# A change to a kernel

A Trainium2 kernel in raw Bass. Each change is traced through the code before it is run; then its result is given, and at the end why.

## The inputs

From the reference program:

~~~python
D_MODEL = 1024
BATCH = 1
SEQ = 512
DEPTH = 2
HEAD_DIM = 64
N_A_LAYERS = DEPTH // 2
N_B_LAYERS = DEPTH - N_A_LAYERS
MEM_LEN = 256
MEM_HEADS = 4
MEM_W = MEM_HEADS * HEAD_DIM
CONV_W = D_MODEL - MEM_W
CONV_K = 31
NSA_HEADS = (D_MODEL - MEM_W) // HEAD_DIM
NSA_W = NSA_HEADS * HEAD_DIM
NSA_KV_GROUPS = 2
HEADS_PER_GROUP = NSA_HEADS // NSA_KV_GROUPS
CMP_L = 32
CMP_STRIDE = 16
CMP_HID = 256
SEL_L = 64
N_SEL = 16
WIN = 512
Q_BLOCK = 128
D_FF = 4 * D_MODEL
KV_W = 6 * NSA_KV_GROUPS * HEAD_DIM
A_IN_W = 2 * CONV_W + MEM_W
B_IN_W = NSA_W + MEM_W + 3 * NSA_HEADS
DEPTH_2 = 1
RWKV_HEADS = 8
RWKV_WIDTH = RWKV_HEADS * HEAD_DIM
ATT_Q_HEADS = 8
ATT_KV_HEADS = 2
ATT_GROUP = ATT_Q_HEADS // ATT_KV_HEADS
ATT_WIDTH = ATT_Q_HEADS * HEAD_DIM
KV_WIDTH = ATT_KV_HEADS * HEAD_DIM
WINDOW = 128
BLOCK = 128
DECAY_LORA = 32
ICLR_LORA = 32
GATE_LORA = 96
D_FF_2 = 2816
N_BRANCH = 2
RMS_EPS = 1e-6
GN_EPS = 64e-5
ATT_COLS = ATT_WIDTH + 2 * KV_WIDTH
DEPTH_3 = 1
CHUNK = 64
def setup_inputs(seed=0):
    out = dict(first_inputs(seed))
    for name, value in second_inputs(seed + 1).items():
        if name != "x":
            out[name + "_2"] = value
    for name, value in third_inputs(seed + 2).items():
        if name != "x":
            out[name + "_3"] = value
    return out
def setup_inputs(seed=0):
    import zlib
    import numpy as np
    out = dict(_drawn_inputs(seed))
    spreads = {}
    factors = {'b_gate_b': 8.0, 'cmp_pe_k': 3.62, 'b_ada_3': 4.495, 'ssm_d_3': 5.839, 'b_glu_3': 6.192}
    for name, (base, spread) in spreads.items():
        noise = np.random.default_rng([zlib.crc32(name.encode()), seed]).standard_normal(out[name].shape)
        drawn = base * np.exp(spread * noise) if base else spread * noise
        out[name] = __import__('jax').numpy.asarray(drawn.astype(out[name].dtype))
    for name, factor in factors.items():
        out[name] = (out[name] * factor).astype(out[name].dtype)
    return out
~~~

## The kernel

This version passes the check below. Parts that the changes do not touch are left out, as marked.

~~~python
from contextlib import ExitStack
from typing import Callable, NamedTuple
import numpy as np
import concourse.bass as bass
from concourse import mybir
F = mybir.dt.float32
R = mybir.dt.float32r
I32 = mybir.dt.int32
ALU = mybir.AluOpType
ACT = mybir.ActivationFunctionType
AX = mybir.AxisListType
MUL, ADD, SUB, MAX, MIN = ALU.mult, ALU.add, ALU.subtract, ALU.max, ALU.min
class Clock:
    draft = True
    def __init__(self, sem, by=1):
        self.sem, self.by, self.n, self.of = sem, by, 0, {}
        self.named = set()
    def up(self, *name):
        self.n += self.by
        if name:
            self.mark(*name)
        return self.sem, self.by
    def mark(self, *name):
        assert name not in self.named, name
        self.named.add(name)
        self.of[name] = self.n
    def at(self, *name):
        return self.sem, (self.of.get(name, 0) if Clock.draft else self.of[name])
    def now(self):
        return self.sem, self.n
    def restart(self):
        self.n, self.named = 0, set()
class Ring:
    def __init__(self, tiles, former=None, at=0):
        self.former, self.at = former, at
        self.tiles, self.keys, self.n, self.given, self.slot = tiles, [], 0, {}, {}
    def take(self, *key):
        i, m = self.n, len(self.tiles)
        self.n += 1
        if Clock.draft:
            self.keys.append(key)
            self.slot[key] = self.tiles[i % m]
        assert self.keys[i] == key
        free = (None, 0) if i < m else self.given.get(self.keys[i - m], (None, 0))
        if i < m and self.former:
            free = self.former.last_of(self.at + i)
        assert Clock.draft or i < m or free[1], self.keys[i - m]
# ... lines 48 to 53 stand in the diff
    def of(self, *key):
        return self.slot.get(key, self.tiles[0]) if Clock.draft else self.slot[key]
    def give(self, clock, *key):
        up = clock.up(*key)
        self.given[key] = clock.now()
        return up
    def also(self, clock, *key):
        self.given[key] = clock.now()
# ... lines 62 to 64 left out
    def then_inc(self, sem, by):
        return self
# ... lines 67 to 70 left out
    def wait_ge(self, sem, v):
        if v > self.met.get(id(sem), 0):
            self.met[id(sem)] = v
            if self.eng is not None:
                self.eng.wait_ge(sem, v)
# ... lines 76 to 78 left out
    def mm(self, out, lhsT, rhs, start, stop):
        if self.eng is None:
            return IDLE
        return self.eng.matmul(out, lhsT, rhs, start=start, stop=stop, skip_group_check=True)
# ... lines 83 to 88 left out
    def f(self, out, src, func, bias=None, scale=1.0, accum=None):
        if self.eng is None:
            return IDLE
        kw = {} if accum is None else {"accum_out": accum}
        if bias is not None:
            kw["bias"] = bias
        return self.eng.activation(out, src, func, scale=scale, **kw)
class Vec(Seq):
    def tt(self, out, a, b, op):
        return IDLE if self.eng is None else self.eng.tensor_tensor(out, a, b, op)
# ... lines 99 to 106 left out
    def red(self, out, src, op, negate=False):
        if self.eng is None:
            return IDLE
        return self.eng.tensor_reduce(out, src, AX.X, op, negate=True) if negate else \
# ... lines 111 to 129 left out
def run(gen):
    for _ in gen:
        pass
class Next(NamedTuple):
    name: str
    gain: Callable
# ... lines 136 to 142 stand in the diff
        sem = lambda name: ctx.enter_context(nc.semaphore(name))
        self.P, self.C, self.D, self.G = Clock(sem("pe")), Clock(sem("act")), Clock(sem("dve")), Clock(sem("pool"))
        banks = [ctx.enter_context(nc.psum_tensor(f"bank{i}", [128, 512], F)) for i in range(8)]
        self.ps, self.po = Ring(banks[0:6]), Ring(banks[6:8])
# ... lines 147 to 150 left out
        self.raw = [sb(f"raw{i}", [128, 2048]) for i in range(self.NRAW)]
        self.lent_base = -(-nc.sbuf_base // 32) * 32
        self.whi = [sb(f"whi{i}", [128, 2048], R) for i in range(self.NSPL)]
        self.wlo = [sb(f"wlo{i}", [128, 2048], R) for i in range(self.NSPL)]
# ... lines 155 to 163 left out
        self.scr = Ring([sb(f"scr{i}", [128, 512]) for i in range(3)])
        self.sq = Ring([sb(f"sq{i}", [128, 512]) for i in range(2)])
        self.mods, self.mc, self.macc = sb("mods", [128, 48]), sb("mc", [128, 8]), sb("macc", [128, 512])
        self.act_base = -(-nc.sbuf_base // 32) * 32
        self.ah, self.al = sb("ah", [128, 8, 512], R), sb("al", [128, 8, 512], R)
        self.stage_base = -(-nc.sbuf_base // 32) * 32
        self.raw_in = [Clock(sem(f"raw_in{i}"), 16) for i in range(self.NRAW)]
        self.x_in = [Clock(sem(f"x_in{k}"), 16) for k in range(8)]
        self.small_in = {n: Clock(sem(f"in_{n}"), 16) for n in ("cst", "masks", "mem", "w2k", "w2v", "ssm")}
        self.gate_out = [Clock(sem(f"gate_out{i}"), 16) for i in range(2)]
        self.gate_in = [Clock(sem(f"gate_in{i}"), 16) for i in range(2)]
        self.u_in = [Clock(sem(f"u_in{i}"), 16) for i in range(2)]
        self.tab_out = {n: Clock(sem(f"tab_{n}"), 16) for n in ("zero", "XT", "TM", "WC")}
        self.stored = Clock(sem("stored"), 16)
        self.clocks = [self.P, self.C, self.D, self.G, *self.raw_in, *self.x_in, *self.small_in.values(),
                       *self.gate_out, *self.gate_in, *self.u_in, *self.tab_out.values(), self.stored]
# ... lines 180 to 186 stand in the diff
        return (ctx or self.ctx).enter_context(self.nc.sbuf_tensor(f"{name}_{self.n}", shape, dt))
    def tiles_at(self, base, end, shapes, rounded=()):
        out, o = {}, 0
        for n, shape in shapes.items():
            self.n += 1
            out[n] = self.nc.alloc_sbuf_tensor_at(f"{n}_{self.n}", [128, *shape], R if n in rounded else F,
                                                  offset=base + o)
            o += -(-4 * int(np.prod(shape)) // 32) * 32
        assert base + o <= end, base + o - end
        return out
# ... lines 197 to 203 left out
    def p(self, name, j=0, n=1):
        o, _ = PAR[name]
        return self.par[:, o + j:o + j + n]
# ... lines 207 to 213 stand in the diff
        if Clock.draft:
            self.loads.append((kind, src, kt, nw, after, gain))
        return i, self.raw[i % self.NRAW][:, 0:kt * nw].rearrange("p (k n) -> p k n", k=kt)
    def slab(self, W, r0, kt, c0, nw, after=None, gain=None):
        src = W[r0:r0 + kt * 128, c0:c0 + nw].rearrange("(k p) n -> p k n", p=128)
# ... lines 219 to 228 stand in the diff
            if other is not own and (banks or own is not self.P):
# ... lines 230 to 232 left out
    def sync(self, s):
        for i, (kind, src, kt, nw, after, gain) in enumerate(self.loads):
            slot = i % self.NRAW
# ... lines 236 to 243 left out
            s.dma(dst, src).then_inc(*self.raw_in[slot].up(i))
        for k in range(8):
            s.wait_ge(*self.C.at("y", k))
# ... lines 247 to 266 stand in the diff
                    g.tt(w, w, gain(k).unsqueeze(2).to_broadcast([128, 4, nw]), MUL).then_inc(*G.up())
                g.wait_ge(*G.now())
            for c in range(0, m, 1024):
                s = slice(c, min(c + 1024, m))
                g.ts(hi[:, s], raw[:, s], 1.0, MUL, 0.0, ADD).then_inc(*G.up())
            g.wait_ge(*G.now())
# ... lines 273 to 278 left out
    def lin(self, e, name, W, r0, kt, cols, act, ready=None, staggered=True, after=None,
            between=None, gain=None, start=0, behind=None, ahead=None, held=None, unread=0):
        P = self.P
        per = 2048 // (kt * 128) if kt in (1, 2, 4, 8) else 2
        n = start
        while n < len(cols):
# ... lines 285 to 287 left out
            hi, lo, split = self.slab(W, r0, kt, cols[n], 128 * m, (lambda n=n: held(n)) if held else after, gain)
# ... lines 289 to 316 left out
    def lin_opening(self, e, parts, act, high, low, order=range(8), unread=0):
        P, rows, slabs = self.P, [], []
        for name, n0, W, cols in parts:
            hi, lo, split = self.slab(W, 0, 8, cols[0], 128 * len(cols))
# ... lines 321 to 326 left out
        for k in order:
            ah, al = act(k)
            e.wait_ge(*high(k))
            for name, n, bank, hi, lo, s, split in rows:
                e.wait_ge(*split)
                e.mm(bank[:, :], hi[:, k, s], ah, k == order[0], False)
                e.mm(bank[:, :], lo[:, k, s], ah, False, False)
            e.wait_ge(*low(k))
            for name, n, bank, hi, lo, s, split in rows:
                t = e.mm(bank[:, :], hi[:, k, s], al, False, k == order[-1])
# ... lines 337 to 343 stand in the diff
        banks = []
        for t in range(nt):
# ... lines 346 to 349 left out
        for k0 in range(0, kt, step):
            hi, lo, split = self.slab(W, r0 + 128 * k0, step, c0, nw, after, gain)
# ... lines 352 to 356 left out
            for k, t in order:
                ah, al = act(k0 + k, t)
# ... lines 359 to 374 left out
        bank, free = self.ps.take(name, "sum")
# ... lines 376 to 380 left out
    def squares_pe(self, e, name, kt, n, unread=0):
        bank, free = self.ps.take(name, "sum")
# ... lines 383 to 398 left out
    def root_act(self, a, name, n, d, eps, after, ring=None):
# ... lines 400 to 423 left out
    def running_sum_pe(self, e, name, after, ring=None):
        bank, free = (ring or self.ps).take(name, "sum")
# ... lines 426 to 428 left out
    def roots_pe(self, e, name, after, by_token, ring=None):
# ... lines 430 to 485 left out
    def scaled_dve(self, d, name, x, gain, kt, n, hi, lo, free, bias=None, amid=None):
        D = self.D
# ... lines 488 to 507 left out
    def high_act(self, a, name, kt, n, hi, free, bias=None, amid=None):
# ... lines 509 to 518 left out
    def headnorm_roots_act(self, a, name, src, nt, ready, ss, sq, scale=1.0 / 64, eps=None):
        C = self.C
# ... lines 521 to 538 left out
        D = self.D
# ... lines 540 to 560 left out
        return dict(p=[self.sb("p", [128, 512], F, sc) for _ in range(self.NP)],
                    pt=[self.sb("pt", [128, 512], F, sc) for _ in range(self.NT - 2)] + self.sq.tiles,
                    st=self.sb("st", [128, self.NSM, 4, 2], F, sc))
    def small_of(self, T, i, n=1):
        t = T["st"][:, i // 2 % self.NSM, :, :]
        return [t[:, c, i % 2:i % 2 + n] for c in range(4)]
    def stream(self, e, bank, n, cols=None):
        for _ in range(n):
# ... lines 569 to 571 left out
        bank, free = self.nsa_b.take(name, "cs", qi)
# ... lines 573 to 580 left out
        bank, free = self.nsa_t.take(name, "cs turned", qi)
# ... lines 582 to 595 left out
        D, nm = self.D, self.cmp_s[:, 0, :]
        bank = self.nsa_b.of(name, "cs", qi)[:, 0:384].rearrange("p (h n) -> p h n", h=12)
        d.wait_ge(*self.P.at(name, "cs", qi))
        d.red(nm, bank, MAX, negate=True).then_inc(*D.up())
# ... lines 600 to 603 left out
        D = self.D
# ... lines 605 to 619 left out
    def attention_pe(self, e, name, units, T, ready, streams={}, blocks=0, lag=0, rings=None):
        P, (sr, tr) = self.P, rings or (self.ps, self.ps)
# ... lines 622 to 679 left out
        for free in (*sr.last(4), *tr.last(2)) if rings else ():
            e.wait_ge(*free)
    def attention_act(self, a, name, units, T, out, blocks=0, lag=0, rings=None):
        C, (sr, tr) = self.C, rings or (self.ps, self.ps)
# ... lines 684 to 713 left out
    def attention_dve(self, d, name, units, T, out=None, between=None, blocks=0, lag=0, rings=None):
        D, (sr, tr) = self.D, rings or (self.ps, self.ps)
# ... lines 716 to 798 left out
                        h1=[sb("h1", [128, 2, 64], F, s2) for _ in range(2)],
# ... lines 800 to 821 left out
            return dict(hh=self.sb("hh", [128, 2, 4, 512], R, sc), hl=self.sb("hl", [128, 2, 4, 512], R, sc),
                        gt=[self.sb("gt", [128, 512], F, sc) for _ in range(4)])
# ... lines 824 to 856 left out
        P, C, D = self.P, self.C, self.D
        banks = []
# ... lines 859 to 872 left out
        bank, free = self.ps.take("cv", j)
# ... lines 874 to 902 left out
        D, last = self.D, [None, None]
        banks = [self.po.of("taps", i) for i in range(2)]
# ... lines 905 to 937 left out
        bank, free = self.po.take("xin", "opening")
# ... lines 939 to 943 left out
    def conformer_pe(self, e):
        P, C, D = self.P, self.C, self.D
        W, A = self.A["a_w_in"][0], self.A
# ... lines 947 to 998 left out
        P, C, D = self.P, self.C, self.D
# ... lines 1000 to 1101 left out
        P, C, D = self.P, self.C, self.D
# ... lines 1103 to 1200 left out
    def residual_dve(self, d, name, scale, nxt=None, squares=True):
# ... lines 1202 to 1211 left out
        i, self.ada_n = self.ada_n, self.ada_n + 1
# ... lines 1213 to 1219 left out
        bank, free = self.ps.take("ada", n)
# ... lines 1221 to 1225 left out
    def ada_dve(self, d):
        D = self.D
        i, self.ada_d = self.ada_d, self.ada_d + 1
# ... lines 1229 to 1231 left out
        if part < 2:
# ... lines 1233 to 1237 left out
            for k in range(4):
# ... lines 1239 to 1244 left out
                t.then_inc(*(D.up() if k < 3 else D.up("ada part", n, part)))
            self.raw_free[r] = D.now()
            return
# ... lines 1248 to 1257 stand in the diff
                             for kind, W in (("gate", gate), ("value", up))])
                    continue
                for kind, W in (("gate", gate), ("value", up)):
                    if W is not None:
                        later = (lambda: [normed(3 if opening else 7)]) if g or (gate and p0) else None
                        cols = [W[1] + 128 * c for c in groups[g][p0:p0 + 2]]
                        self.lin(e, (name, kind, g, p0), W[0], 0, 8, cols, self.xact, normed,
                                 between=None if g or p0 or (gate and kind == "value") else between, after=later,
                                 unread=5 if g == p0 == 0 and name in ("mlp0", "mlp1", "ffn2") and W is (gate or up) else 0)
        def second(g):
            u, end = g % 2, last and g == len(groups) - 1
            self.lin(e, (name, "down", g), down, 512 * g, len(groups[g]), [128 * n for n in range(8)],
                     lambda k: (T["hh"][:, u, k, :], T["hl"][:, u, k, :]),
                     lambda k: self.D.at(name, "h", g, k), False,
                     behind=(lambda n: self.sums_behind_pe(e, last, n)) if end else None)
        for g in range(len(groups) + 1):
            if g < len(groups):
                first(g)
                if g == len(groups) - 1:
                    self.P.mark("used", name)
                if ada:
                    self.ada_pe(e)
            if g:
                second(g - 1)
                if ada and g < len(groups):
                    self.ada_pe(e)
    def relu_act(self, a, name, T, g, p0):
        for i in range(p0, p0 + 2):
            gt = T["gt"][i][:, :]
# ... lines 1287 to 1292 left out
    def relu_dve(self, d, name, T, g, p0):
        for i in range(p0, p0 + 2):
# ... lines 1295 to 1298 left out
            d.stt(T["gt"][i][:, :], self.ps.of(*key)[:, :], 0.0, self.rb[:, :], MAX, MUL).then_inc(
                *self.ps.give(self.D, *key))
            self.D.mark(name, "relu", g, i)
        for i in range(p0, p0 + 2):
# ... lines 1303 to 1309 stand in the diff
            if rooted:
                a.wait_ge(*D.at(name, "rooted", g, i))
                a.f(gt, gt, ACT.Silu).then_inc(*C.up(name, "silu", g, i))
            else:
                a.wait_ge(*P.at(*key))
                if g:
# ... lines 1316 to 1328 stand in the diff
                key = ((name, "gate", g, p0), i - p0)
                d.wait_ge(*P.at(*key))
                if g:
                    d.wait_ge(*D.at(name, "made", g - 1, i))
                d.tt(T["gt"][i][:, :], self.ps.of(*key)[:, :], self.rb[:, :], MUL).then_inc(*self.ps.give(D, *key))
                D.mark(name, "rooted", g, i)
        for i in pair:
            s, free = self.scr.take(name, "h", g, i)
            key = ((name, "value", g, p0), i - p0)
            d.wait_ge(*free)
            d.wait_ge(*P.at(*key))
            d.wait_ge(*C.at(name, "silu", g, i))
            d.tt(s[:, :], T["gt"][i][:, :], self.ps.of(*key)[:, :], MUL).then_inc(*self.ps.give(D, *key))
            if rooted:
# ... lines 1343 to 1357 stand in the diff
                else:
                    self.relu_act(a, name, T, g, p0)
        if squares:
            self.sums_act_in_psum(a, name, len(groups) - 1, nxt)
    def sums_act_in_psum(self, a, name, g, nxt):
        C = self.C
# ... lines 1364 to 1378 left out
    def sums_dve_in_psum(self, d, name, g, n, nxt):
        C, D = self.C, self.D
        def low(k):
# ... lines 1382 to 1386 left out
        def square(k):
# ... lines 1388 to 1390 left out
            if k > 1:
                d.wait_ge(*D.at(name, "xsq", k - 1))
            d.tt(self.rb[:, :], self.rb[:, :], self.sq.of(name, "xsq", k)[:, :], ADD).then_inc(
# ... lines 1394 to 1398 left out
                    square(k)
# ... lines 1400 to 1410 stand in the diff
                    else:
                        self.relu_dve(d, name, T, g, p0)
                    if turns:
                        turns(g)
                if ada:
                    self.ada_dve(d)
            if g:
                end = g == len(groups)
                if end:
                    D.mark(name, "rb free")
                for n in range(8):
                    key = ((name, "down", g - 1), n)
                    d.wait_ge(*P.at(*key))
                    d.wait_ge(*D.at(name, "sum", g - 2, n) if g > 1 else (None, 0))
                    bank = self.ps.of(*key)
                    if end and squares:
                        add(d, n, bank, bank[:, :]).then_inc(*D.up(name, "x", n))
                        self.sums_dve_in_psum(d, name, g - 1, n, nxt)
# ... lines 1429 to 1436 stand in the diff
                    self.ada_dve(d)
# ... lines 1438 to 1442 left out
    def relu_mlp_act(self, a, l, nxt, last=None):
# ... lines 1444 to 1449 left out
    def relu_mlp_dve(self, d, l, nxt, amid=None):
        name = f"mlp{l}"
        self.roots_dve(d, f"n{name}", False)
        add = lambda d, n, bank, out: d.tt(out, self.x[:, n, :], bank[:, :], ADD)
        self.mlp_dve(d, name, False, 32, self.mlp1_t[l], add, True, True, True, nxt, amid=amid)
# ... lines 1455 to 1470 left out
        P, T, banks = self.P, self.cmp_t, []
# ... lines 1472 to 1487 left out
        P, C, T = self.P, self.C, self.cmp_t
        bank, free = self.ps.take(name, "cmp")
# ... lines 1490 to 1502 left out
        P, D = self.P, self.D
        bank, free = self.ps.take("cmpk", "keys")
# ... lines 1505 to 1520 left out
        C, kb = self.C, self.cmp_t["kb"]
# ... lines 1522 to 1532 left out
        P, C, D = self.P, self.C, self.D
# ... lines 1534 to 1539 left out
        P, C = self.P, self.C
        a.wait_ge(*P.at("cmpk", "keys"))
        src = self.ps.of("cmpk", "keys")[:, 0:64].rearrange("p (g n) -> p g n", g=2)[:, :, 0:31]
# ... lines 1543 to 1553 left out
        T = self.cmp_t
# ... lines 1555 to 1561 left out
        C, D, T = self.C, self.D, self.cmp_t
        bank, ss = self.ps.of("cmpk", "cmp"), self.sm[0:31, 0:2]
# ... lines 1564 to 1591 left out
        return dict(nt=4, ss=self.bss[i], sq=self.sq.tiles), lambda t: self.bq[:, t, 512 * i:512 * i + 512]
# ... lines 1593 to 1600 left out
    def nsa_pe(self, e):
        P, C, D, A = self.P, self.C, self.D, self.A
        W = A["b_w_in"][0]
# ... lines 1604 to 1834 left out
    def some(gen, n):
        for _ in range(n):
            if next(gen, 0) == 0:
                return
# ... lines 1839 to 1851 left out
    def mixer2_pe(self, e):
        P, C, D, A, m = self.P, self.C, self.D, self.A, self.m2
        W, normed = A["w_in_2"][0], lambda k: D.at("nmix2", k)
        self.lin(e, "shift", W, 0, 8, [128 * n for n in range(12)] + [1472, 1600], self.xact, normed,
                 between=self.roots_once(e, "nmix2", "ffn1", True))
# ... lines 1857 to 1874 left out
        self.attention_pe(e, "swa", self.swa_units(), self.swa_at, [C.at("swk", "turned", 1)], {0: 6, 2: 8})
# ... lines 1876 to 1882 stand in the diff
            bank, free = self.po.take("mrg2", "unread")
# ... lines 1884 to 2137 left out
    def layout3(self):
# ... lines 2139 to 2161 left out
        rest = self.tiles_at(R + 6 * 8192, R + 6 * 8192 + 4 * NSSM + 3200, dict(H0=[4, 65], H1=[4, 65], Y1=[8, 2, 32]))
        self.H, self.Y1 = [rest["H0"], rest["H1"]], rest["Y1"]
# ... lines 2164 to 2170 stand in the diff
        at = lambda o, n, m: self.macc[:, o:o + n * m].rearrange("p (a b) -> p a b", b=m)
        shared = dict(st=self.macc[:, 400:432], z=at(432, 4, 4), t=at(448, 4, 4))
# ... lines 2173 to 2234 left out
    def opening_pe(self, e, T, parts):
        self.factors_pe(e, T)
        self.lin_opening(e, parts, self.xact, lambda k: self.C.at(T["name"], "hi", k), lambda k: self.D.at(T["name"], k),
                         unread=7 if T is self.ln1 else 0)
# ... lines 2239 to 2396 left out
    def ln1_act(self, a):
# ... lines 2398 to 2400 left out
        for k in range(9):
            if k < 8:
                a.wait_ge(*self.D.at("nffn3", "first", k))
                a.f(self.x[:, k, :], self.scr.of("nffn3", k)[:, :], ACT.Identity, scale=g[:, k:k + 1],
# ... lines 2405 to 2416 stand in the diff
            self.last_dve(d)
            d.tt(s[:, :], s[:, :], nmr, ADD).then_inc(*D.up(name, "first", k))
        first(0)
        for k in range(8):
# ... lines 2421 to 2431 left out
            R = self.factor_dve(d, T, 3)
# ... lines 2433 to 2468 left out
    def mixer3_pe(self, e):
# ... lines 2470 to 2484 left out
        bank, free = self.st_a.take("st", "unread", 1)
# ... lines 2486 to 2492 stand in the diff
            self.lin(e, "glu", A["w_glu_3"][0], 0, 4, [128 * n for n in range(4)],
                     lambda k: (self.ah[:, 4 + k, :], self.al[:, 4 + k, :]), lambda k: D.at("glu", "lo", k), after=second)
# ... lines 2495 to 3096 left out
            d.tt(gr, gr, w, ADD).then_inc(*D.up("ssm", j, "turn"))
# ... lines 3098 to 3115 stand in the diff
        self.relu_mlp_pe(e, 0, "out0")
# ... lines 3117 to 3783 left out
PAR, NPAR = _place(list(_PARW.items()))
_SSMW = dict(a_re=16, a_im=16, log_dt=16, b_re=256, b_im=256, c_re=256, c_im=256)
SSM, NSSM = _place(list(_SSMW.items()))
# ... lines 3787 to 3848 left out
~~~

## The check

Each version is built for the chip and then run in the instruction-level simulator with its race detector on. The run must end, and the outputs must be finite and agree with the reference within bounds. A version can fail by a data race, a semaphore race, a deadlock, NaN or inf, wrong values, a read of memory that it has not written, or a refusal by the build. The simulator fills memory that was never written with NaN and refuses most reads of bytes that still belong to an earlier tile.

## Change 1, to the kernel above

~~~diff
--- before.py
+++ after.py
@@ -48,6 +48,9 @@
         return self.slot[key], free
     def last(self, m):
         return [self.given.get(key, (None, 0)) for key in self.keys[self.n - m:self.n]]
+    def room(self, *key):
+        i, m = (0 if Clock.draft else self.keys.index(key)), len(self.tiles)
+        return self.given.get(self.keys[i - m], (None, 0)) if i >= m else (None, 0)
     def last_of(self, tile):
         i = self.n - 1 - (self.n - 1 - tile) % len(self.tiles)
         return self.given.get(self.keys[i], (None, 0))
@@ -136,7 +139,7 @@
     used: str
     late: bool
 class Net:
-    NRAW, NSPL = 3, 3
+    NRAW, NSPL, PIECES = 3, 3, 12
     def __init__(self, nc, ctx, A, out):
         self.nc, self.ctx, self.A, self.out = nc, ctx, A, out
         self.n = 0
@@ -180,7 +183,8 @@
         self.rings = [self.ps, self.po, self.nsa_s, self.nsa_t, self.nsa_b, self.st_s, self.st_a, self.st_o, self.st_m, self.scr, self.sq]
         c, self.rt = self.c, self.sm[:, 56:60]
         self.ident, self.ones = c("ident"), c("ones")
-        self.loads, self.raw_free, self.split_free, self.ada_at, self.u_before, self.query_load = [], {}, {}, {}, {}, {}
+        self.loads, self.raw_free, self.piece_free, self.ada_at, self.u_before, self.query_load = [], {}, {}, {}, {}, {}
+        self.split_at, self.pair_at, self.pair_first = {}, {}, {}
         self.layout()
     def sb(self, name, shape, dt=F, ctx=None):
         self.n += 1
@@ -207,7 +211,7 @@
     def restart(self):
         for x in (*self.clocks, *self.rings):
             x.restart()
-        self.n_load = self.n_split = self.ada_n = self.ada_d = 0
+        self.n_load = self.n_split = self.n_piece = self.n_pair = self.ada_n = self.ada_d = 0
     def load(self, kind, src, kt, nw, after, gain=None):
         i = self.n_load
         self.n_load += 1
@@ -219,10 +223,153 @@
         self.load("split", src, kt, nw, after, gain)
         j = self.n_split
         self.n_split += 1
-        hi, lo = (t[j % self.NSPL][:, 0:kt * nw].rearrange("p (k n) -> p k n", k=kt) for t in (self.whi, self.wlo))
+        q = self.split_at[j] = self.pieces(4, 4)
+        hi, lo = (t[q // 4 % self.NSPL][:, 0:kt * nw].rearrange("p (k n) -> p k n", k=kt) for t in (self.whi, self.wlo))
         return hi, lo, self.G.at("split", j)
-    def slab_done(self):
-        self.split_free[self.n_split - 1] = self.P.now()
+    def slab_done(self, j=None):
+        q = self.split_at[self.n_split - 1 if j is None else j]
+        for i in range(q, q + 4):
+            self.piece_free[i] = self.P.now()
+    def pieces(self, n, align=1):
+        while self.n_piece % align:
+            self.piece_free[self.n_piece] = self.free_piece(self.n_piece)
+            self.n_piece += 1
+        self.n_piece += n
+        return self.n_piece - n
+    def free_piece(self, q):
+        return self.piece_free.get(q - self.PIECES, (None, 0))
+    def piece(self, tiles, q):
+        t = tiles[q // 4 % self.NSPL][:, 512 * (q % 4):512 * (q % 4) + 512]
+        return t.rearrange("p (k n) -> p k n", k=4)
+    BLOCKS = "A11", "A12", "S1", "S2", "A22", "S4", "S3"
+    OPENS, CLOSES = (0, 1, 2, 4), (1, 4, 5, 6)
+    def block_of(self, s, name):
+        w = self.raw[self.pair_at[s][0] % self.NRAW][:, :].rearrange("p (k n) -> p k n", k=8)
+        at = dict(A11=w[:, 0:4, 0:128], A12=w[:, 4:8, 0:128], A21=w[:, 0:4, 128:256], A22=w[:, 4:8, 128:256])
+        four = lambda t: t[:, :].rearrange("p (k n) -> p k n", k=4)
+        at.update(S3=at["A21"], S1=four(self.sums_t[0]), S2=four(self.sums_t[1]), S4=four(self.sums_t[2]))
+        return at[name]
+    def token_block(self, n, k):
+        if n in (3, 4, 6):
+            i = (3, 4, 6).index(n)
+            return self.tok_t["hi"][i][:, k, :], self.tok_t["lo"][i][:, k, :]
+        row, c = {0: (k, 0), 1: (4 + k, 0), 2: (k, 256), 5: (4 + k, 256)}[n]
+        return self.ah[:, row, c:c + 256], self.al[:, row, c:c + 256]
+    def pair_pe(self, e, key, W, c0, after=None, first=False):
+        P, C, D = self.P, self.C, self.D
+        src = W[0:1024, c0:c0 + 256].rearrange("(k p) n -> p k n", p=128)
+        i, _ = self.load("pairs", src, 8, 256, after)
+        s, self.n_pair = self.n_pair, self.n_pair + 1
+        q = self.pieces(7)
+        self.pair_at[s] = i, q
+        banks = []
+        for n in range(2):
+            bank, free = self.ps.take(key, n)
+            e.wait_ge(*free)
+            banks.append(bank)
+        a, c, b, m = (bank[:, 256 * h:256 * h + 256] for bank in banks for h in range(2))
+        for n, out in enumerate((b, a, c, b, m, c, b)):
+            e.wait_ge(*D.at("low", s, n))
+            if first and n in (2, 3, 4, 6):
+                e.wait_ge(*D.at(key[0], "tokens", n))
+            if n == 3:
+                e.wait_ge(*C.at(key, "P1"))
+            elif n == 5:
+                e.wait_ge(*C.at(key, "P5"))
+            elif n == 6:
+                e.wait_ge(*C.at(key, "U2"))
+            hi, lo = self.piece(self.whi, q + n), self.piece(self.wlo, q + n)
+            for k in range(4):
+                xh, xl = self.token_block(n, k)
+                e.mm(out, hi[:, k, :], xh, k == 0 and n in self.OPENS, False)
+                e.mm(out, hi[:, k, :], xl, False, False)
+                t = e.mm(out, lo[:, k, :], xh, False, k == 3 and n in self.CLOSES)
+            t.then_inc(*P.up(key, "product", n))
+            self.piece_free[q + n] = P.now()
+    def pair_sums_pool(self, g, s):
+        G, D, b = self.G, self.D, lambda name: self.block_of(s, name)
+        used = lambda name: D.at("low", s - 1, self.BLOCKS.index(name)) if s else (None, 0)
+        g.wait_ge(*used("S1"))
+        g.tt(b("S1"), b("A22"), b("A21"), ADD).then_inc(*G.up("sum", s, "S1"))
+        g.wait_ge(*G.now())
+        g.tt(b("S3"), b("A11"), b("A21"), SUB).then_inc(*G.up("sum", s, "S3"))
+        g.wait_ge(*used("S2"))
+        g.tt(b("S2"), b("S1"), b("A11"), SUB).then_inc(*G.up("sum", s, "S2"))
+        g.wait_ge(*used("S4"))
+        g.wait_ge(*G.now())
+        g.tt(b("S4"), b("A12"), b("S2"), SUB).then_inc(*G.up("sum", s, "S4"))
+    def pair_high_act(self, a, s):
+        i, q = self.pair_at.get(s, (0, 0))
+        for n, name in enumerate(self.BLOCKS):
+            a.wait_ge(*self.free_piece(q + n))
+            a.wait_ge(*(self.raw_in[i % self.NRAW].at(i) if name[0] == "A" else self.G.at("sum", s, name)))
+            a.f(self.piece(self.whi, q + n), self.block_of(s, name), ACT.Copy).then_inc(*self.C.up("high", s, n))
+            yield
+    def pair_low_dve(self, d, s):
+        i, q = self.pair_at.get(s, (0, 0))
+        for n, name in enumerate(self.BLOCKS):
+            d.wait_ge(*self.C.at("high", s, n))
+            d.tt(self.piece(self.wlo, q + n), self.block_of(s, name), self.piece(self.whi, q + n).bitcast(F),
+                 SUB).then_inc(*self.D.up("low", s, n))
+            self.raw_free[i] = self.D.now()
+            yield
+    def pair_parts_act(self, a, key, m1, m2, free1, free2):
+        P, C = self.P, self.C
+        X, Y = self.ps.of(key, 0), self.ps.of(key, 1)
+        a.wait_ge(*P.at(key, "product", 0))
+        a.wait_ge(*free1)
+        a.f(m1[:, 0:256], Y[:, 0:256], ACT.Copy).then_inc(*C.up(key, "P1"))
+        yield
+        a.wait_ge(*P.at(key, "product", 2))
+        a.wait_ge(*free2)
+        a.f(m2[:, 256:512], X[:, 256:512], ACT.Copy).then_inc(*C.up(key, "P5"))
+        yield
+        a.wait_ge(*P.at(key, "product", 3))
+        a.f(m1[:, 256:512], Y[:, 0:256], ACT.Copy).then_inc(*C.up(key, "U2"))
+        yield
+        a.wait_ge(*P.at(key, "product", 4))
+        a.f(m2[:, 0:256], Y[:, 256:512], ACT.Copy).then_inc(*C.up(key, "P4"))
+        yield
+    def pair_first_dve(self, d, key, m1):
+        d.wait_ge(*self.C.at(key, "U2"))
+        d.wait_ge(*self.P.at(key, "product", 5))
+        d.tt(m1[:, :], m1[:, :], self.ps.of(key, 0)[:, :], ADD).then_inc(*self.ps.give(self.D, key, 0))
+    def pair_second_dve(self, d, key, m2):
+        d.wait_ge(*self.C.at(key, "P4"))
+        d.wait_ge(*self.P.at(key, "product", 6))
+        m = m2[:, :].rearrange("p (h t) -> p h t", h=2)
+        u = self.ps.of(key, 1)[:, 0:256].unsqueeze(1).to_broadcast([128, 2, 256])
+        d.tt(m, m, u, ADD).then_inc(*self.ps.give(self.D, key, 1))
+    def token_values(self):
+        v, w = self.tok_t["v"]
+        return v[:, :, 0:256], v[:, :, 256:512], w[:, :, 0:256], w[:, :, 256:512]
+    def token_value_act(self, a, name, k, src, shift):
+        a.f(self.tok_t["v"][k // 4][:, k % 4, :], src, ACT.Identity, bias=shift).then_inc(*self.C.up(name, "token value", k))
+    def token_sums_dve(self, d, name):
+        D, (v11, v12, v21, v22) = self.D, self.token_values()
+        d.wait_ge(*self.C.at(name, "token value", 7))
+        d.tt(v11, v12, v11, SUB).then_inc(*D.up(name, "sum of tokens", 2))
+        d.wait_ge(*D.now())
+        d.tt(v12, v22, v12, SUB).then_inc(*D.up(name, "sum of tokens", 6))
+        d.wait_ge(*D.now())
+        d.tt(v22, v22, v11, SUB).then_inc(*D.up(name, "sum of tokens", 3))
+        d.wait_ge(*D.now())
+        d.tt(v21, v21, v22, SUB).then_inc(*D.up(name, "sum of tokens", 4))
+    def token_parts(self, n):
+        v11, v12, v21, v22 = self.token_values()
+        src = {2: v11, 3: v22, 4: v21, 6: v12}[n]
+        if n == 2:
+            return src, self.ah[:, 0:4, 256:512], self.al[:, 0:4, 256:512]
+        i = (3, 4, 6).index(n)
+        return src, self.tok_t["hi"][i][:, :, :], self.tok_t["lo"][i][:, :, :]
+    def tokens_high_act(self, a, name, n):
+        src, hi, _ = self.token_parts(n)
+        a.wait_ge(*self.D.at(name, "sum of tokens", n))
+        a.f(hi, src, ACT.Copy).then_inc(*self.C.up(name, "tokens", n))
+    def tokens_low_dve(self, d, name, n):
+        src, hi, lo = self.token_parts(n)
+        d.wait_ge(*self.C.at(name, "tokens", n))
+        d.tt(lo, src, hi.bitcast(F), SUB).then_inc(*self.D.up(name, "tokens", n))
     def barrier(self, e, own, name, banks=False):
         own.mark("end", name)
         for other in (self.P, self.C, self.D):
@@ -247,20 +394,25 @@
             s.dma(self.out[128 * k:128 * k + 128, :], self.x[:, k, :]).then_inc(*self.stored.up())
         s.wait_ge(*self.stored.now())
     def gpsimd(self, g):
-        G, j, stick = self.G, 0, True
+        G, j, pair, stick = self.G, 0, 0, True
         for i, (kind, src, kt, nw, after, gain) in enumerate(self.loads):
             if kind == "ssm" and stick:
                 stick = False
                 self.stick_pool(g)
-            if kind != "split":
+            if kind not in ("split", "pairs"):
                 continue
             m, slot = kt * nw, i % self.NRAW
-            raw, hi, lo = self.raw[slot], self.whi[j % self.NSPL], self.wlo[j % self.NSPL]
             for w in after() if after else ():
                 g.wait_ge(*w)
             g.wait_ge(*self.raw_in[slot].at(i))
-            if j >= self.NSPL:
-                g.wait_ge(*self.split_free.get(j - self.NSPL, (None, 0)))
+            if kind == "pairs":
+                self.pair_sums_pool(g, pair)
+                pair += 1
+                continue
+            q = self.split_at[j]
+            raw, hi, lo = self.raw[slot], self.whi[q // 4 % self.NSPL], self.wlo[q // 4 % self.NSPL]
+            for p in range(q, q + 4):
+                g.wait_ge(*self.free_piece(p))
             if gain:
                 for k in range(0, kt, 4):
                     w = raw[:, nw * k:nw * k + 4 * nw].rearrange("p (k n) -> p k n", k=4)
@@ -337,7 +489,7 @@
                 if k == order[-1]:
                     t.then_inc(*P.up(name, n))
         for j in slabs:
-            self.split_free[j] = P.now()
+            self.slab_done(j)
     def lin_tok(self, e, name, W, r0, kt, c0, nw, act, nt, ready=None, between=None, gain=None, after=None,
                 amid=None):
         P = self.P
@@ -1248,10 +1400,17 @@
         d.wait_ge(*self.P.at("ada", n))
         d.tt(self.mods[:, 4 * n:4 * n + 4], self.ps.of("ada", n)[:, 0:4], self.p("b_ada", 4 * n, 4), ADD).then_inc(
             *self.ps.give(D, "ada", n))
-    def mlp_pe(self, e, name, gate, up, down, nt, T, ada, between=None, opening=None, last=None):
+    def mlp_pe(self, e, name, gate, up, down, nt, T, ada, between=None, opening=None, last=None, pairs=None):
         normed = lambda k: self.D.at(f"n{name}", k)
         groups = self.mlp_groups(nt)
+        def paired(g):
+            for p0 in range(0, len(groups[g]), 2):
+                for kind, W in (("gate", gate), ("value", up)):
+                    self.pair_first.setdefault(name, self.n_pair)
+                    self.pair_pe(e, (name, kind, g, p0), W[0], W[1] + 128 * groups[g][p0], pairs, g == 1 and not p0 and kind == "gate")
         def first(g):
+            if pairs and g:
+                return paired(g)
             for p0 in range(0, len(groups[g]), 2):
                 if opening and g == p0 == 0:
                     opening([((name, kind, 0, 0), 0, W[0], [W[1], W[1] + 128])
@@ -1303,7 +1462,7 @@
             d.wait_ge(*self.C.at(name, "hh", g, i))
             d.tt(T["hl"][:, g % 2, i, :], T["gt"][i][:, :], T["hh"][:, g % 2, i, :].bitcast(F), SUB).then_inc(
                 *self.D.up(name, "h", g, i))
-    def gated_act(self, a, name, T, g, pair, p0, rooted):
+    def gated_act(self, a, name, T, g, pair, p0, rooted, amid=None):
         P, C, D = self.P, self.C, self.D
         for i in pair:
             key, gt = ((name, "gate", g, p0), i - p0), T["gt"][i][:, :]
@@ -1316,13 +1475,114 @@
                     a.wait_ge(*D.at(name, "made", g - 1, i))
                 a.f(gt, self.ps.of(*key)[:, :], ACT.Silu).then_inc(*self.ps.give(C, *key))
                 C.mark(name, "silu", g, i)
+        if amid:
+            amid()
         for i in pair:
-            if g > 1:
-                a.wait_ge(*P.at((name, "down", g - 2), 7))
-            a.wait_ge(*D.at(name, "made", g, i))
-            a.f(T["hh"][:, g % 2, i, :], self.scr.of(name, "h", g, i)[:, :], ACT.Copy).then_inc(
-                *C.up(name, "hh", g, i))
-    def gated_dve(self, d, name, T, g, pair, p0, rooted):
+            self.hidden_high_act(a, name, T, g, i)
+    def hidden_high_act(self, a, name, T, g, i):
+        if g > 1:
+            a.wait_ge(*self.P.at((name, "down", g - 2), 7))
+        a.wait_ge(*self.D.at(name, "made", g, i))
+        a.f(T["hh"][:, g % 2, i, :], self.scr.of(name, "h", g, i)[:, :], ACT.Copy).then_inc(
+            *self.C.up(name, "hh", g, i))
+    def hidden_low_dve(self, d, name, T, g, i):
+        d.wait_ge(*self.C.at(name, "hh", g, i))
+        d.tt(T["hl"][:, g % 2, i, :], self.scr.of(name, "h", g, i)[:, :], T["hh"][:, g % 2, i, :].bitcast(F),
+             SUB).then_inc(*self.scr.give(self.D, name, "h", g, i))
+    def paired_silu_act(self, a, name, T, g, i):
+        gt = T["gt"][i][:, :]
+        a.wait_ge(*self.D.at(name, "gate", g, i))
+        a.f(gt, gt, ACT.Silu).then_inc(*self.C.up(name, "silu", g, i))
+    def paired_act(self, a, name, T, g, tiles, more):
+        D, some, s = self.D, self.some, self.pair_first.get(name, 0) + 4 * (g - 1)
+        for p0 in range(0, len(tiles), 2):
+            pair = (p0, p0 + 1)
+            m = [T["gt"][i] for i in pair]
+            parts = self.pair_parts_act(a, (name, "gate", g, p0), *m, *(D.at(name, "made", g - 1, i) for i in pair))
+            s += 1
+            high = self.pair_high_act(a, s)
+            some(parts, 1)
+            if p0:
+                self.hidden_high_act(a, name, T, g, p0 - 2)
+                self.hidden_high_act(a, name, T, g, p0 - 1)
+            some(high, 1)
+            some(parts, 1)
+            some(high, 1)
+            some(parts, 1)
+            some(high, 1)
+            some(parts, 1)
+            run(high)
+            keys = [(name, "h", g, i) for i in pair]
+            parts = self.pair_parts_act(a, (name, "value", g, p0), *(self.scr.of(*k) for k in keys),
+                                        *(self.scr.room(*k) for k in keys))
+            s += 1
+            within = p0 + 2 < len(tiles)
+            high = self.pair_high_act(a, s)
+            some(parts, 1)
+            for i in pair:
+                self.paired_silu_act(a, name, T, g, i)
+            some(high, within)
+            some(parts, 1)
+            some(high, within)
+            some(parts, 1)
+            some(high, within)
+            some(parts, 1)
+            if within or more:
+                some(high, 4 if within else 3)
+        for i in pair:
+            self.hidden_high_act(a, name, T, g, i)
+        if more:
+            run(high)
+    def paired_dve(self, d, name, T, g, tiles, more):
+        C, D, some, s = self.C, self.D, self.some, self.pair_first.get(name, 0) + 4 * (g - 1)
+        def made(p0):
+            for i in (p0, p0 + 1):
+                up = self.scr.of(name, "h", g, i)
+                if i > p0:
+                    self.pair_second_dve(d, (name, "value", g, p0), up)
+                d.wait_ge(*C.at(name, "silu", g, i))
+                d.wait_ge(*D.now())
+                d.tt(up[:, :], T["gt"][i][:, :], up[:, :], MUL).then_inc(*D.up(name, "made", g, i))
+        for p0 in range(0, len(tiles), 2):
+            m1, m2 = T["gt"][p0], T["gt"][p0 + 1]
+            s += 1
+            low = self.pair_low_dve(d, s)
+            if p0:
+                made(p0 - 2)
+                some(low, 2)
+                self.hidden_low_dve(d, name, T, g, p0 - 2)
+                self.hidden_low_dve(d, name, T, g, p0 - 1)
+                some(low, 2)
+            else:
+                some(low, 4)
+            self.pair_first_dve(d, (name, "gate", g, p0), m1)
+            D.mark(name, "gate", g, p0)
+            run(low)
+            s += 1
+            low = self.pair_low_dve(d, s)
+            self.pair_second_dve(d, (name, "gate", g, p0), m2)
+            D.mark(name, "gate", g, p0 + 1)
+            up = [self.scr.take(name, "h", g, i)[0] for i in (p0, p0 + 1)]
+            within = p0 + 2 < len(tiles)
+            if within:
+                some(low, 4)
+            self.pair_first_dve(d, (name, "value", g, p0), up[0])
+            if within:
+                run(low)
+        made(p0)
+        yield
+        for i in (p0, p0 + 1):
+            if more:
+                some(low, 1)
+            yield
+            if more:
+                some(low, 1)
+            self.hidden_low_dve(d, name, T, g, i)
+            yield
+        if more:
+            for _ in low:
+                yield
+    def gated_dve(self, d, name, T, g, pair, p0, rooted, amid=None):
         P, C, D = self.P, self.C, self.D
         if rooted:
             for i in pair:
@@ -1343,15 +1603,28 @@
                 d.wait_ge(*D.now())
                 d.tt(s[:, :], s[:, :], self.rb[:, :], MUL).then_inc(*D.up())
             D.mark(name, "made", g, i)
+        if amid:
+            amid()
         for i in pair:
-            d.wait_ge(*C.at(name, "hh", g, i))
-            d.tt(T["hl"][:, g % 2, i, :], self.scr.of(name, "h", g, i)[:, :], T["hh"][:, g % 2, i, :].bitcast(F),
-                 SUB).then_inc(*self.scr.give(D, name, "h", g, i))
-    def mlp_act(self, a, name, gated, nt, T, rooted, squares, nxt, extra=None):
+            self.hidden_low_dve(d, name, T, g, i)
+    def mlp_act(self, a, name, gated, nt, T, rooted, squares, nxt, extra=None, pairs=False):
         groups = self.mlp_groups(nt)
         for g in range(len(groups)):
             if extra:
                 extra(g)
+            if pairs and g:
+                self.paired_act(a, name, T, g, groups[g], g + 1 < len(groups))
+                continue
+            if pairs:
+                self.gated_act(a, name, T, 0, (0, 1), 0, rooted)
+                for n in (3, 6, 4):
+                    self.tokens_high_act(a, name, n)
+                def amid():
+                    run(self.pair_high_act(a, self.pair_first.get(name, 0)))
+                    a.wait_ge(*self.P.at((name, "value", 0, 2), 1))
+                    self.tokens_high_act(a, name, 2)
+                self.gated_act(a, name, T, 0, (2, 3), 2, rooted, amid)
+                continue
             for p0 in range(0, len(groups[g]), 2):
                 if gated:
                     self.gated_act(a, name, T, g, range(p0, min(p0 + 2, len(groups[g]))), p0, rooted)
@@ -1400,11 +1673,22 @@
         if n == 7:
             square(6)
             square(7)
-    def mlp_dve(self, d, name, gated, nt, T, add, rooted, squares, ada, nxt, turns=None, amid=None):
+    def mlp_dve(self, d, name, gated, nt, T, add, rooted, squares, ada, nxt, turns=None, amid=None, pairs=False):
         P, C, D = self.P, self.C, self.D
         groups = self.mlp_groups(nt)
         for g in range(len(groups) + 1):
-            if g < len(groups):
+            rest = iter(())
+            if pairs and 0 < g < len(groups):
+                rest = self.paired_dve(d, name, T, g, groups[g], g + 1 < len(groups))
+                next(rest)
+            elif pairs and g == 0:
+                self.gated_dve(d, name, T, 0, (0, 1), 0, rooted)
+                self.token_sums_dve(d, name)
+                for n in (3, 6, 4):
+                    self.tokens_low_dve(d, name, n)
+                run(self.pair_low_dve(d, self.pair_first.get(name, 0)))
+                self.gated_dve(d, name, T, 0, (2, 3), 2, rooted, lambda: self.tokens_low_dve(d, name, 2))
+            elif g < len(groups):
                 for p0 in range(0, len(groups[g]), 2):
                     if gated:
                         self.gated_dve(d, name, T, g, range(p0, min(p0 + 2, len(groups[g]))), p0, rooted)
@@ -1429,8 +1713,10 @@
                         continue
                     add(d, n, bank, self.x[:, n, :]).then_inc(*self.ps.give(D, *key))
                     D.mark(name, "sum", g - 1, n)
+                    next(rest, None)
                     if end:
                         D.mark(name, "x", n)
+                run(rest)
                 if end and amid:
                     amid()
                 if ada and not end:
@@ -1876,7 +2162,7 @@
         self.barrier(e, P, "swa")
         wkv = WkvPe(self, e)
         self.rwkv_order(wkv)
-        assert Clock.draft or self.n_split % 3 == self.RWKV_SLOT, self.n_split
+        assert Clock.draft or self.n_piece // 4 % 3 == self.RWKV_SLOT, self.n_piece
         def last():
             run(wkv.post(3))
             self.barrier(e, P, "rwkv")
@@ -2164,7 +2450,15 @@
         self.tables = self.nc.dram_tensor("tables_3", (4, 3, 128, 2048), F).ap()
         self.mrg3 = self.merge_tiles(R + 4 * 6144, end, 0, [None, t["yS"]])
         self.layout_norms()
+        self.layout_pairs()
         self.gates3 = self.nc.dram_tensor("gates_3", (16, 128, 512), F).ap()
+    def layout_pairs(self):
+        R, block = self.stage_base, [4, 256]
+        t = self.tiles_at(R, R + 8192, dict(h0=block, l0=block), ("h0", "l0"))
+        t.update(self.tiles_at(R + 6 * 8192, 229344, dict(h1=block, l1=block, h2=block, l2=block, s=[512]), ("h1", "l1", "h2", "l2")))
+        v = [self.tiles_at(R + 8192 * i, R + 8192 * i + 8192, dict(v=[4, 512]))["v"] for i in (2, 4)]
+        self.tok_t = dict(hi=[t[f"h{i}"] for i in range(3)], lo=[t[f"l{i}"] for i in range(3)], v=v)
+        self.sums_t = [*self.sq.tiles, t["s"]]
     def mod(self, i, k):
         return self.mods[:, 8 * i + k:8 * i + k + 1]
     def layout_norms(self):
@@ -2405,12 +2699,15 @@
                     bias=b[:, k:k + 1]).then_inc(*self.C.up("ln1", "x", k))
             if k:
                 self.normed_high_act(a, self.ln1, k - 1, lambda k: self.mod(3, k), self.P.at("used", "out3"))
+                self.token_value_act(a, "ffn3", k - 1, self.scr.of("nffn3", k - 1)[:, :], self.mod(3, k - 1))
     def ln1_dve(self, d):
         D, T, name = self.D, self.ln1, "nffn3"
         self.ln1_stats_dve(d)
         def first(k):
             s, free = self.scr.take(name, k)
             d.wait_ge(*free)
+            if k > 2:
+                d.wait_ge(*self.C.at("ffn3", "token value", k - 3))
             r = self.factor_dve(d, T, 0)
             d.tt(s[:, :], self.x[:, k, :], r, MUL).then_inc(*D.up())
             nmr = self.factor_dve(d, T, 1)
@@ -2486,7 +2783,7 @@
         e.wait_ge(*free)
         self.stream(e, bank, 14).then_inc(*self.st_a.give(P, "st", "unread", 1))
         self.barrier(e, P, "stick", True)
-        assert Clock.draft or self.n_split % 3 == self.MERGE_SLOT, self.n_split
+        assert Clock.draft or self.n_piece // 4 % 3 == self.MERGE_SLOT, self.n_piece
         first = lambda: [P.at("st", "a", 31), P.at("ssm", 2, "y")]
         second = lambda: [D.at("st", "lw", 31), P.at("ssm", 3, "y")]
         def glu():
@@ -3098,18 +3395,19 @@
     def ffn3_pe(self, e):
         W = self.A["w_ffn_in_3"][0]
         self.mlp_pe(e, "ffn3", (W, 0), (W, 2816), self.A["w_ffn_out_3"][0], 22, self.mlp1_t[0], False,
-                    opening=lambda parts: self.opening_pe(e, self.ln1, parts), last=self.ln2)
+                    opening=lambda parts: self.opening_pe(e, self.ln1, parts), last=self.ln2,
+                    pairs=lambda: [self.P.at("nffn3", "xsq", 7)])
         self.factors_pe(e, self.ln2)
     def ffn3_act(self, a):
         self.ln1_act(a)
-        self.mlp_act(a, "ffn3", True, 22, self.mlp1_t[0], False, False, None)
+        self.mlp_act(a, "ffn3", True, 22, self.mlp1_t[0], False, False, None, pairs=True)
         self.norm_squares_act(a, self.ln2)
         self.ln2_act(a)
     def ffn3_dve(self, d):
         self.ln1_dve(d)
         self.ln2_weights_dve(d)
         add = lambda d, n, bank, out: d.stt(out, bank[:, :], self.mod(5, n), self.x[:, n, :], MUL, ADD)
-        self.mlp_dve(d, "ffn3", True, 22, self.mlp1_t[0], add, False, False, False, None)
+        self.mlp_dve(d, "ffn3", True, 22, self.mlp1_t[0], add, False, False, False, None, pairs=True)
         self.ln2_dve(d)
     def tensor(self, e):
         self.conformer_pe(e)
~~~

### Trace

1. Hunks in order.
 - `Ring.room`: returns the release point of the key one ring length earlier.
 - `PIECES = 12`: the whi/wlo tiles are counted as 12 pieces of 512 columns.
 - `piece_free`, `split_at`, `pair_at`, `pair_first` replace `split_free`; `restart` zeroes `n_piece` and `n_pair`.
 - `slab`, `slab_done`, `pieces`, `free_piece`, `piece`: slab slots now come from piece numbers.
 - `pair_pe` and its helpers: seven products per 256-column weight pair into two `ps` banks, weight sums on Pool, high parts on ACT, low parts on DVE, copies out on ACT, final adds on DVE.
 - `token_*`: sums of token blocks in `tok_t`, with `ah`/`al` rows 0–3, columns 256:512 overwritten.
 - `gpsimd` gains a "pairs" branch; `lin_opening` calls `slab_done(j)`.
 - `mlp_pe/act/dve`, `gated_*`, `paired_*`: groups 1 and later of ffn3 use pairs.
 - Two slot asserts, `layout_pairs`, `ln1_act`/`ln1_dve` and the ffn3 calls.

2. Piece counting. A slab calls `pieces(4, 4)`, so q is a multiple of 4 and `q // 4 % 3` is the old `j % 3` while no pairs have run. Pool waits on `free_piece(p)` for p = q..q+3, and the release of q−12 is the release of slab j−3. A pair takes seven pieces; a following slab after n_piece = 7 skips piece 7, and `pieces` copies `free_piece(7)` forward, so the skipped piece keeps its earlier release. This closes.

3. Pair geometry. `slab` shape 8×256 gives 2048 columns, the raw tile's width. A11 is rows 0:4, columns 0:128; a block is 4×128 = 512 columns, equal to a piece. The `sums_t` tiles are [128, 512]. S3 is written over A21 by Pool, and S1 = A22 + A21 is completed first through `g.wait_ge(*G.now())`. Reuse of S1, S2 and S4 waits for `low` of pair s−1, which follows ACT's `high` of the same block. Both readers are covered.

4. Is the algebra right? S1 = A21+A22, S2 = S1−A11, S3 = A11−A21, S4 = A12−S2. In `token_sums_dve` v11 becomes B12−B11 (T1), v12 becomes B22−B12 (T3), v22 becomes B22−T1 (T2), v21 becomes B21−T2, the negative of Winograd's T4. The products are P1=A11·B11, P2=A12·B21, P5=S1·T1, P6=S2·T2, −P4, P3=S4·B22, P7=S3·T3. The wanted outputs are P1+P2, U2+P5+P3, U3−P4 and U3+P5, with U2 = P1+P6 and U3 = U2+P7. The DVE adds form these, provided that quarter `b` really holds U3 at the end. Algebra closes on that condition.

5. PSUM quarters. `a, c, b, m` enumerate bank 0 half 0, bank 0 half 1, bank 1 half 0, bank 1 half 1. The order `(b, a, c, b, m, c, b)` gives:
 - n=0, P1, bank 1 [0:256], start.
 - n=1, P2, bank 0 [0:256], start.
 - n=2, P5, bank 0 [256:512], start.
 - n=3, P6, bank 1 [0:256], adds, making U2.
 - n=4, −P4, bank 1 [256:512], start.
 - n=5, P3, bank 0 [256:512], adds.
 - n=6, P7, bank 1 [0:256], should add, making U3.

6. Are the starts compatible? `e.mm(out, hi[:, k, :], xh, k == 0 and n in self.OPENS, False)` with `OPENS = (0, 1, 2, 4)`. The Trainium skill, on its PSUM page, states that a starting matmul clears the written bits of the whole 2 KiB bank on the quadrants it writes, not only those of its own columns, and that a later matmul without start overwrites where the bit is clear. Each bank tile is [128, 512] float32, exactly 2 KiB, and each output has 128 partitions, so all quadrants are covered.
 - The n=2 start clears the bits of `a`. P2 is already complete and `a` is only read, so nothing is lost.
 - The n=4 start clears the bits of `b` while U2 stands in it. At n=6, k=0 the first matmul has start False because 6 is not in OPENS; it finds clear bits and overwrites U2. The remaining eleven matmuls add. `b` ends as P7 alone.

7. Could another copy of U2 repair that? ACT copies U2 to `m1[:, 256:512]` after product 3, and that copy serves the upper-half output only. `pair_second_dve` does `d.tt(m, m, u, ADD)` with `u = self.ps.of(key, 1)[:, 0:256]`, reading `b` directly. So m2 becomes P7−P4 and P7+P5, each short by U2. Every second tile of each gate and value pair in groups 1 to 5 is wrong: 22 tiles make groups of 4,4,4,4,4,2, so 9 of the 18 paired tiles are affected. Values are finite and much too far off, since P1+P6 is a full-size term. `skip_group_check=True` stands in `mm`, so a group check need not refuse it.

8. Are bank accesses ordered? n=3 waits for C "P1", n=5 for "P5", n=6 for "U2". Product 4 waits only for `low` (and for its tokens on the first pair). ACT's U2 copy reads bank 1 after product 3, so it may overlap product 4 writing the other half of bank 1. Likewise the P4 copy may overlap product 6. The same skill page lists such same-bank, same-quadrant overlap as a collision even on disjoint columns. Whether the check's detector works at bank granularity for disjoint columns is not shown; byte ranges do not overlap. This is a possible B, dependent on timing.

9. Tokens. `ah` rows 0:4, 256:512 are overwritten by `tokens_high_act(…, 2)` after `P.at((name,"value",0,2),1)`, the last reader in group 0. For the first pair PE waits on `tokens` at n = 2, 3, 4 and 6. The scr reuse in `ln1_dve` waits for "token value" k−3, matching three slots. This closes.

10. Deadlock? For g=1 and p0=0, ACT does the gate parts with next highs between; DVE issues lows in the same order. The value's highs are finished before the value's parts. For p0=2, `room` of the fourth key waits on `hidden_low_dve` of p0−2, which precedes the gate's first add on DVE. The last group has two tiles and no `more`, so no high is asked beyond the final pair. No cycle seen.

11. Space. h0 and l0 fill exactly 8192 bytes. The second call asks 4×4096+2048 = 18432 bytes from `R + 6*8192`; `tiles_at` asserts against 229344. `stage_base` cannot be formed from the printed lines, nor the addresses of `mlp1_t[0]`, so overlap there stays open.

12. Weighing. The lost U2 is met on every schedule, in the first paired group, and nothing restores it. The bank overlap in step 8 is possible and would be reported sooner if the detector counts banks. The certain fault ranks first: the run is expected to end with finite but wrong outputs.

Verdict before the run: it gives wrong values (chance of passing: 24 in 100).

### Result

The version failed with a data race.

~~~text
PsumBankConflict: PSUM bank conflict (core 0): Activation READ(bank0) and the earlier PE WRITE(bank0) both use PSUM bank 0, partitions 0-31, and nothing orders them: the earlier instruction is PE instruction #14804 and engine Activation is only synchronized with PE instructions through #14792.
Prior Instruction I-16731 :  PE Matmult out=[dt.float32@bank0_set+256:[[512, 128], [1, 256]]] in=[dt.float32r@h1_219_159_set+768:[[1024, 128], [1, 256]], dt.float32r@wlo0_7_set+384:[[2048, 128], [1, 128]]] start_tensor_calc=False stop_tensor_calc=True tile_size=(128, 128) tile_position=(0, 0)  update:S[pe]++1
Current Instruction I-21852 : ACT Activation wait:S[pe]>=1533 out=[dt.float32@gt_63_set+256:[[512, 128], [1, 256]]] in=[dt.float32@bank0_set:[[512, 128], [1, 256]], 0, 1, 0] func=ActivationFunctionType.Copy  update:S[act]++1
~~~

## Trying a fix

Step 8: ACT's U2 copy waits for `S[pe]>=1533`, product 3's end at #14792; #14804, twelve matmuls later, ends product 4 in bank0. Product 4 needs "U2", product 6 "P4". Step 6's lost U2 remains: without start, product 4 still overwrites, its bits cleared by product 0.

~~~diff
--- before.py
+++ after.py
@@ -243,5 +243,5 @@
         return t.rearrange("p (k n) -> p k n", k=4)
     BLOCKS = "A11", "A12", "S1", "S2", "A22", "S4", "S3"
-    OPENS, CLOSES = (0, 1, 2, 4), (1, 4, 5, 6)
+    OPENS, CLOSES = (0, 1, 2), (1, 4, 5, 6)
     def block_of(self, s, name):
         w = self.raw[self.pair_at[s][0] % self.NRAW][:, :].rearrange("p (k n) -> p k n", k=8)
@@ -275,8 +275,10 @@
             if n == 3:
                 e.wait_ge(*C.at(key, "P1"))
+            elif n == 4:
+                e.wait_ge(*C.at(key, "U2"))
             elif n == 5:
                 e.wait_ge(*C.at(key, "P5"))
             elif n == 6:
-                e.wait_ge(*C.at(key, "U2"))
+                e.wait_ge(*C.at(key, "P4"))
             hi, lo = self.piece(self.whi, q + n), self.piece(self.wlo, q + n)
             for k in range(4):
~~~

Every ACT read of a pair bank now precedes the next PE write there, and product 6 adds to an intact U2. The new "P4" wait may pass through ACT's third high part of the next pair; that needs Pool's S1 and the current pair's lows, already issued, so no cycle appears. Remaining risks are the overlaps of `tok_t` with unseen tiles, ordering in left-out code, and the rounding of the seven-product form. Chance of passing: 72 in 100.

The patched version passed the check.

The pass confirms the waits and the edited starts together; neither was run alone, and the patched version was not run on a chip. The patch cures both faults: the waits put each copy-out before the next product in its bank, and product 6 now adds to U2. It gives up the overlaps of product 4 with the U2 copy and of product 6 with the P4 copy. A bank of its own for product 4 would be another place to mend.

## Why change 1 failed

The deciding rule, in the message and on the Trainium skill's PSUM page: two engines must not use one bank and quadrant at once, even on disjoint columns. Before the change these products did not exist; the printed `lin_opening` writes one output over a whole bank, `bank[:, :]`, so no other half could be written beside a copy-out.

The second rule is the same page's zero region: a start clears the bits of the whole bank on the quadrants that it writes, so only the first group opened in that bank and those quadrants needs it, provided that the others' columns are disjoint.

A chip would be harmed whenever the two accesses overlap: the page gives PSUM_COLLISION and, for colliding reads, mostly wrong data.

The trace in hindsight. Step 8 found the exact pair but closed it with "This is a possible B, dependent on timing", and step 12 ranked it below wrong values. It left open whether disjoint byte ranges satisfy the detector, although the PSUM page that it cites says that disjoint columns collide. It also treated a missing order as a matter of timing, while the printed waits leave the pair unordered on every schedule. The race stopped the run before any output was compared, so it comes ahead of wrong values.

The second fault, of steps 6 and 7, follows from the zero-region rule, but its effect on values was not run alone. The patched version does not have it: product 4 no longer starts, and the start at n=2 still clears only the bits of the finished P2 and of columns not yet written.

To carry over. When two accumulation results share one PSUM bank and a quadrant, check for each copy-out that no matmul into that bank and quadrant can run unordered beside it. Where no chain of waits orders the two, count it as a bank conflict even with disjoint columns. Check too whether a start for one result clears the written bits of a sum still open in the other.
